# A change to a kernel

A Trainium2 kernel in Tile for eight cores. Each change is traced through the code before it is run; then its result is given, and at the end why.

## The inputs

From the reference program:

~~~python
D_MODEL = 1024
BATCH = 1
SEQ = 512
DEPTH = 1
HEAD_DIM = 64
D_MIX = D_MODEL
NSA_WIDTH = D_MIX // 2
NSA_HEADS = NSA_WIDTH // HEAD_DIM
NSA_KV_HEADS = 2
NSA_GQA = NSA_HEADS // NSA_KV_HEADS
KV_WIDTH = NSA_KV_HEADS * HEAD_DIM
CMP_BLOCK = 32
CMP_STRIDE = 16
CMP_HIDDEN = 2 * HEAD_DIM
SEL_BLOCK = 64
SEL_TOPK = 16
WINDOW = 512
Q_BLOCK = 64
N_BRANCH = 3
RWKV_WIDTH = D_MIX - NSA_WIDTH
RWKV_HEADS = RWKV_WIDTH // HEAD_DIM
DECAY_LORA = 64
AAA_LORA = 64
GATE_LORA = 128
D_FF = 4 * D_MODEL
RMS_EPS = 1e-6
GN_EPS = HEAD_DIM * 1e-5
NEG_BIG = -1e30
FORCED_SCORE = 1e6
NSA_SIZES = (NSA_WIDTH,) + (KV_WIDTH,) * 6 + (NSA_HEADS * N_BRANCH,)
RWKV_SIZES = (RWKV_WIDTH,) * 3 + (DECAY_LORA, AAA_LORA, GATE_LORA)
NSA_COLS = sum(NSA_SIZES)
RWKV_COLS = sum(RWKV_SIZES)
D_IN_PROJ = NSA_COLS + RWKV_COLS
kernel_name = 'hybrid_nsa_rwkv7_layer'
_first_inputs = setup_float32
_narrow_inputs = setup_float32
~~~

The reference program's inputs, by name, type and shape, before any split over the cores:

~~~text
x: bfloat16 [1, 512, 1024]
ln_mix_g: bfloat16 [1, 1024]
w_in: bfloat16 [1, 1024, 3096]
nsa_gate_b: bfloat16 [1, 24]
q_norm_g: bfloat16 [1, 64]
kc_norm_g: bfloat16 [1, 64]
ks_norm_g: bfloat16 [1, 64]
kw_norm_g: bfloat16 [1, 64]
cmp_k_pos: bfloat16 [1, 32, 64]
cmp_k_w1: bfloat16 [1, 2048, 128]
cmp_k_w2: bfloat16 [1, 128, 64]
cmp_v_pos: bfloat16 [1, 32, 64]
cmp_v_w1: bfloat16 [1, 2048, 128]
cmp_v_w2: bfloat16 [1, 128, 64]
rwkv_mu: bfloat16 [1, 1792]
rwkv_w0: bfloat16 [1, 512]
rwkv_w2: bfloat16 [1, 64, 512]
rwkv_a0: bfloat16 [1, 512]
rwkv_a2: bfloat16 [1, 64, 512]
rwkv_g2: bfloat16 [1, 128, 512]
rwkv_k_k: bfloat16 [1, 512]
rwkv_k_a: bfloat16 [1, 512]
rwkv_r_k: bfloat16 [1, 8, 64]
rwkv_lnx_w: bfloat16 [1, 512]
rwkv_lnx_b: bfloat16 [1, 512]
w_out: bfloat16 [1, 1024, 1024]
ln_ffn_g: bfloat16 [1, 1024]
w_ff1: bfloat16 [1, 1024, 4096]
w_ff2: bfloat16 [1, 4096, 1024]
~~~

## The kernel

This version passes the check below. Parts that the changes do not touch are left out, as marked.

~~~python
import numpy as np
import ml_dtypes
import concourse.bass as bass
from concourse import mybir
F32 = mybir.dt.float32
BF = mybir.dt.bfloat16
AF = mybir.ActivationFunctionType
OP = mybir.AluOpType
AX = mybir.AxisListType
T = 512
D = 1024
C1 = -0.5 * float(np.exp(-0.5))
NEG = -1.0e30
EIGHT = ("core_a", "core_b", "hbm")
def input_shard_spec():
    return {
        "nsa_gate_b": (None, EIGHT),
        "rwkv_w0": (None, EIGHT),
        "rwkv_a0": (None, EIGHT),
        "rwkv_w2": (None, None, EIGHT),
        "rwkv_a2": (None, None, EIGHT),
        "rwkv_g2": (None, None, EIGHT),
# ... lines 23 to 32 left out
    ident = np.eye(128)
# ... lines 34 to 53 left out
    full = np.zeros((8, 128, 512 + 128), np.float32)
# ... lines 55 to 59 left out
def kernel(tc, ins, outs):
# ... lines 61 to 75 left out
    ):
        def bank(tag, bufs, dt=F32, p=128, f=512):
            return ps.tile([p, f], dt, name=tag, tag=tag, bufs=bufs)
        def mm(**kw):
            return bank("mm", 4, **kw)
        def cb(**kw):
            return bank("cb", 4, **kw)
        cst = keep.tile([128, 1152], BF, name="cst")
        tab = keep.tile([128, 640], F32, name="tab")
        valid = keep.tile([128, 4, 32], BF, name="valid")
        ident = cst[:, 0:128]
# ... lines 87 to 93 left out
        wo = keep.tile([128, 8, 1024], BF, name="wo")
        f1 = keep.tile([128, 8, 2048], BF, name="f1")
        f2 = keep.tile([128, 16, 1024], BF, name="f2")
        xres = keep.tile([128, 1024], BF, name="xres")
        mine = keep.tile([128, 4, 2, 128], BF, name="mine")
        va = keep.tile([128, 8], F32, name="va")
        vec = keep.tile([128, 46], F32, name="vec")
        eps = keep.tile([128, 4], F32, name="eps")
        zer = keep.tile([128, 128], BF, name="zer")
        nc.gpsimd.memset(zer[:], 0.0)
        onesb = keep.tile([128, 4], BF, name="onesb")
        nc.gpsimd.memset(onesb[:], 1.0)
        onesf = keep.tile([128, 64], F32, name="onesf")
# ... lines 107 to 113 left out
        warm = sb.tile([128, 512], BF, name="warm", tag="sqy")
        nc.gpsimd.memset(warm[:], 0.5)
        xt_ = [pr.tile([128, 1024], BF, name="x", tag="x", bufs=4) for _ in range(4)]
        xd = ins["x"][0].rearrange("(t p) d -> p t d", p=128)
        gbc = pr.tile([128, 1024], BF, name="gbc")
        wi = ins["w_in"][0].rearrange("(k p) c -> p k c", p=128)
        w_lo = pr.tile([128, 8, 128], BF, name="w_lo")
        w_xg = pr.tile([128, 8, 128], BF, name="w_xg")
        w_kq = pr.tile([128, 8, 2, 64], BF, name="w_kq")
        w_vr = pr.tile([128, 8, 2, 64], BF, name="w_vr")
        w_ks = sb.tile([128, 8, 2, 64], BF, name="w_ks")
        w_kv = sb.tile([128, 8, 2, 64], BF, name="w_kv")
        w_tm = sb.tile([128, 8, 131], BF, name="w_tm")
        R0 = 1304
        ra = pr.tile([8, 128], BF, name="ra")
        rb_ = sb.tile([46, 128], BF, name="rb")
# ... lines 130 to 152 left out
        w2d = sb.tile([128, 2, 64], BF, name="w2d")
        nc.gpsimd.dma_start(out=w2d[0:64, 0, :], in_=ins["rwkv_w2"][0])
        nc.gpsimd.dma_start(out=w2d[64:128, 0, :], in_=ins["rwkv_a2"][0])
        g2 = sb.tile([128, 64], BF, name="g2")
# ... lines 157 to 162 left out
        cw1 = sb.tile([128, 2, 16, 128], BF, name="cw1")
        cw2 = sb.tile([128, 2, 64], BF, name="cw2")
        for j, kv in enumerate("kv"):
            dma(out=cw1[:, j], in_=ins[f"cmp_{kv}_w1"][0].rearrange("(a p) c -> p a c", p=128))
            dma(out=cw2[:, j], in_=ins[f"cmp_{kv}_w2"][0])
        dma(out=tab[:], in_=tab_d[bass.ds(pid, 1), :, :].rearrange("a p c -> (a p) c"))
        dma(out=valid[:], in_=val_d[:, :].rearrange("p (t n) -> p t n", t=4))
        gb = sb.tile([128, 3], BF, name="gb")
        dma(out=gb[:], in_=ins["nsa_gate_b"][0:1, :].broadcast_to([128, 3]))
        dma(out=wo[0:64], in_=ins["w_out"][0, 0:512].rearrange("(r p) c -> p r c", p=64))
        dma(out=wo[64:128], in_=ins["w_out"][0, 512:1024].rearrange("(r p) c -> p r c", p=64))
# ... lines 174 to 180 left out
        ss = sb.tile([128, 4], F32, name="ss")
        rsd = sb.tile([128, 4], F32, name="rsd")
        xT = sb.tile([128, 8, 512], BF, name="xT")
        junk = pr.tile([128, 1024], BF, name="junk", bufs=1)
        ENG = mybir.EngineType
        b13 = []
        def proj_tiles2(p, parts, toks):
            for o, ws in parts:
                for t in toks:
                    i = t % 2
                    for k in range(8):
                        for p0, w in ws:
                            m = w.shape[-1]
                            nc.tensor.matmul(p[p0 : p0 + m, o + i * 128 : o + i * 128 + 128], lhsT=w[:, k, :], rhs=xT[:, k, t * 128 : t * 128 + 128], start=(k == 0), stop=(k == 7))
        def proj13(hf, toks):
            proj_tiles2(b13[hf], ((0, [(0, w_lo)]), (256, [(0, w_kq[:].rearrange("p k a c -> p k (a c)"))])), toks)
        region = tc.manual_schedule(engines={ENG.PE, ENG.Activation, ENG.DVE, ENG.Pool})
        region.__enter__()
# ... lines 199 to 206 left out
        nc.gpsimd.tensor_copy(w2d[:, 1, :], w2d[:, 0, :])
        b13.append(mm())
        b13.append(mm())
        for t in range(4):
            pt = cb(dt=BF, f=1024)
            for k in range(8):
                nc.tensor.transpose(pt[:, k * 128 : k * 128 + 128], xt_[t][:, k * 128 : k * 128 + 128], ident)
            if t < 2:
                for _ in range(2):
                    nc.tensor.matmul(pwm[:], lhsT=xt_[t][:, 0:128], rhs=xt_[t][:, 0:512], start=True, stop=True)
            ptv = pt[:].rearrange("p (k c) -> p k c", k=8)
            if t == 3:
                nc.vector.tensor_copy(xT[:, :, t * 128 : t * 128 + 128], ptv)
            else:
                nc.scalar.copy(xT[:, :, t * 128 : t * 128 + 128], ptv)
            if t == 2:
                proj13(0, (0,))
        pv = cb(dt=BF, f=64)
        nc.tensor.transpose(pv[:, 0:8], ra[:], ident[0:8, 0:8])
        nc.vector.tensor_copy(va[:], pv[:, 0:8])
        omu = keep.tile([128, 4], F32, name="omu")
        nc.vector.tensor_scalar(out=omu[:], in0=va[:, 0:4], scalar1=-1.0, scalar2=1.0, op0=OP.mult, op1=OP.add)
        gs = keep.tile([128, 4], F32, name="gs")
# ... lines 230 to 232 left out
        hb = keep.tile([128, 2], F32, name="hb")
# ... lines 234 to 238 left out
        def rdma(**kw):
            i1 = nc.gpsimd.dma_start(**kw)
            tc.add_manual_dep(i1.ins, last_pow.ins.name, nosync(), reason="after the norms")
# ... lines 242 to 251 left out
        for nm, pool in (("z3", pr), ("z4", pr), ("z1", sb), ("z2", sb)):
            zs[nm] = pool.tile([128, 512], F32, name=nm)
        bnd = pr.tile([128, 4], F32, name="bnd")
        def shift_mix(p, n0, n, rows, j, nm, prev=None):
            z = zs[nm][rows]
            nc.scalar.activation(z[:, n0 : n0 + n], p, AF.Identity, scale=omu[rows, j : j + 1])
            nc.vector.scalar_tensor_tensor(out=z[:, n0 + 1 : n0 + n], in0=p[:, 0 : n - 1], scalar=va[rows, j : j + 1], in1=z[:, n0 + 1 : n0 + n], op0=OP.mult, op1=OP.add)
            if prev is not None:
                nc.vector.scalar_tensor_tensor(out=z[:, n0 : n0 + 1], in0=prev, scalar=va[rows, j : j + 1], in1=z[:, n0 : n0 + 1], op0=OP.mult, op1=OP.add)
            return z[:, n0 : n0 + n]
        f32t = lambda nm, p=128, pool=pr: pool.tile([p, 512], F32, name=nm)
        lo = pr.tile([128, 512], BF, name="lo")
        thw, tha, e2, ea = (f32t(n) for n in ("thw", "tha", "e2", "ea"))
        gf, tg_ = tha, zs["z4"]
        sg = sb.tile([128, 512], BF, name="sg")
        ones = pr.tile([128, 256], F32, name="ones")
        nc.gpsimd.memset(ones[:], 1.0)
        Ls = pr.tile([128, 513], F32, name="Ls")
        nc.gpsimd.memset(Ls[:, 0:1], 0.0)
        wst = sb.tile([64, 4], F32, name="wst")
        sqk = pr.tile([128, 512], BF, name="sqk")
        ssk = pr.tile([128, 4], F32, name="ssk")
        rsk = pr.tile([128, 4], F32, name="rsk")
        bk = sb.tile([128, 4, 128], BF, name="bk")
        ar = sb.tile([128, 4, 2, 128], BF, name="ar")
        vb = pr.tile([128, 512], BF, name="vb")
        vt = sb.tile([128, 4, 64], BF, name="vt")
        bkt = sb.tile([128, 4, 128], BF, name="bkt")
        tanhs = []
        c4 = lambda ap: ap.rearrange("p (c t) -> p c t", t=128)
        def window(ap, n):
            return bass.AP(tensor=ap.tensor, offset=ap.offset, ap=[list(ap.ap[0]), [128, 2], [1, n]])
        d1 = pr.tile([128, 4, 129], F32, name="d1")
        qf = sb.tile([128, 512], F32, name="qf")
        def head_a(hf):
            s = 256 * hf
            hs = slice(s, s + 256)
            cs = slice(2 * hf, 2 * hf + 2)
            pb_ = b13[hf]
            if hf == 0:
                nc.vector.tensor_copy(bnd[:, 0:1], pb_[:, 255:256])
                nc.vector.tensor_copy(bnd[0:64, 1:2], pb_[0:64, 511:512])
            z3 = shift_mix(pb_[:, 0:256], s, 256, slice(0, 128), 2, "z3", bnd[:, 0:1] if hf else None)
            tanhs.append(nc.scalar.activation(lo[0:64, hs], z3[0:64], AF.Tanh))
            nc.vector.tensor_copy(lo[64:128, hs], z3[64:128])
            z1 = shift_mix(pb_[0:64, 256:512], s, 256, slice(0, 64), 0, "z1", bnd[0:64, 1:2] if hf else None)
            nc.scalar.activation(sqk[0:64, hs], z1, AF.Square, scale=va[0:64, 4:5])
            nc.gpsimd.tensor_copy(zs["z1"][64:128, hs], z1)
            pwa, pab = cb(), cb()
            nc.tensor.matmul(pwa[:, 0:256], lhsT=w2d[0:64].rearrange("p a c -> p (a c)"), rhs=lo[0:64, hs], start=True, stop=True)
            nc.tensor.matmul(pab[:, 0:256], lhsT=w2d[64:128].rearrange("p a c -> p (a c)"), rhs=lo[64:128, hs], start=True, stop=True)
            tanhs.append(nc.scalar.activation(thw[:, hs], pwa[:, 0:256], AF.Tanh, scale=0.5, bias=hb[:, 0:1]))
            tanhs.append(nc.scalar.activation(tha[:, hs], pab[:, 0:256], AF.Tanh, scale=0.5, bias=hb[:, 1:2]))
            nc.scalar.copy(qf[64:128, hs], pb_[64:128, 256:512])
        def head_a2(hf):
            s = 256 * hf
            cs = slice(2 * hf, 2 * hf + 2)
            psk = cb()
            for i in range(2):
                nc.tensor.matmul(psk[:, i : i + 1], lhsT=sqk[0:64, s + i * 128 : s + i * 128 + 128], rhs=pairones[0:64, 0:1], start=True, stop=True)
            nc.vector.tensor_scalar(out=ssk[:, cs], in0=psk[:, 0:2], scalar1=1e-24, scalar2=None, op0=OP.max)
            nc.gpsimd.tensor_tensor(out=rsk[:, cs], in0=ssk[:, cs], in1=eps[:, 2:4], op=OP.pow)
        prks = {}
        def head_b1(hf):
            s = 256 * hf
            hs = slice(s, s + 256)
            cs = slice(2 * hf, 2 * hf + 2)
            z1 = zs["z1"][:, hs]
            dg = pr.tile([128, 2, 128], F32, name="dg", bufs=2)
            nc.vector.tensor_scalar(out=dg[:, 0, :], in0=ident, scalar1=rsk[:, 2 * hf : 2 * hf + 1], scalar2=None, op0=OP.mult)
            nc.scalar.activation(dg[:, 1, :], ident, AF.Identity, scale=rsk[:, 2 * hf + 1 : 2 * hf + 2])
            prk = cb()
            nc.tensor.matmul(prk[0:64, 0:256], lhsT=onesf[:], rhs=dg[:].rearrange("p a t -> p (a t)"), start=True, stop=True)
            prks[hf] = prk
        def head_b2(hf):
            s = 256 * hf
            hs = slice(s, s + 256)
            cs = slice(2 * hf, 2 * hf + 2)
            z1 = zs["z1"][:, hs]
            prk = prks[hf]
            nc.vector.tensor_tensor_scan(out=Ls[:, 1 + s : 257 + s], data0=thw[:, hs], data1=ones[:], initial=Ls[:, s : s + 1] if hf else 0.0, op0=OP.add, op1=OP.add)
            mid = c4(Ls[:, 1 + s : 257 + s])[:, :, 63:64]
            nc.vector.tensor_tensor(out=d1[:, cs, :], in0=window(Ls[:, s : s + 257], 129), in1=mid.broadcast_to([128, 2, 129]), op=OP.subtract)
            nc.scalar.activation(e2[:, hs], d1[:, cs, 1:129], AF.Exp, scale=-C1)
            nc.scalar.activation(ea[0:64, hs], d1[0:64, cs, 0:128], AF.Exp, scale=C1)
            nc.scalar.activation(ea[64:128, hs], d1[64:128, cs, 1:129], AF.Exp, scale=C1)
            nc.gpsimd.tensor_scalar(out=gf[:, hs], in0=tha[:, hs], scalar1=gs[:, 0:1], scalar2=gs[:, 1:2], op0=OP.mult, op1=OP.add)
            nc.vector.tensor_tensor(out=gf[:, hs], in0=gf[:, hs], in1=e2[:, hs], op=OP.mult)
            nc.vector.scalar_tensor_tensor(out=z1[0:64], in0=z1[0:64], scalar=va[0:64, 4:5], in1=prk[0:64, 0:256], op0=OP.mult, op1=OP.mult)
            nc.vector.tensor_tensor(out=bk[:, cs], in0=c4(z1), in1=c4(gf[:, hs]), op=OP.mult)
            nc.vector.scalar_tensor_tensor(out=ar[0:64, cs, 0, :], in0=c4(z1[0:64]), scalar=-1.0, in1=c4(ea[0:64, hs]), op0=OP.mult, op1=OP.mult)
            nc.vector.tensor_copy(ar[64:128, cs, 0, :], ar[0:64, cs, 0, :])
        def r_part(hf):
            s = 256 * hf
            hs = slice(s, s + 256)
            cs = slice(2 * hf, 2 * hf + 2)
            z2 = zs["z2"][:, hs]
            nc.vector.tensor_tensor(out=ar[64:128, cs, 1, :], in0=c4(z2[64:128]), in1=c4(ea[64:128, hs]), op=OP.mult)
            nc.scalar.copy(ar[0:64, cs, 1, :], ar[64:128, cs, 1, :])
        i64 = ident[0:64, 0:64]
        v2 = lambda ap: ap.rearrange("p (c a) -> p c a", c=2)
        def evac(dst, src, eng):
            if eng == 0:
                nc.vector.tensor_copy(dst, src)
            else:
                nc.scalar.copy(dst, src)
        class H:
            pass
        hv = [H(), H()]
        def tl(name, *shape):
            tag = {"ee20": "q40", "ee21": "q41", "ee40": "q80", "ee41": "q81", "ee0": "q20", "ee1": "q21", "xa10": "s10", "xa11": "s11", "xa20": "s20", "xa21": "s21", "xa30": "s30", "xa31": "s31"}.get(name, name)
            return md.tile([128, *shape], BF, name=name, tag=tag)
        sqn = {"q2": 0, "q4": 1, "q8": 0, "ee2": 0, "ee4": 1}
        def squares(h, src, name, want=(0, 1)):
            dst = tl(name + str(h.i), 2, 2, 128)
            p = cb()
            for i in range(2):
                for a in want:
                    nc.tensor.matmul(p[:, i * 256 + a * 128 : i * 256 + a * 128 + 128], lhsT=src(i, 1 - a), rhs=src(i, a), start=True, stop=True)
            pv_ = p[:].rearrange("p (c a t) -> p c a t", c=2, a=2)
            if len(want) == 2:
                evac(dst[:], pv_, (sqn[name] + h.i + 1) % 2)
            else:
                evac(dst[:, :, want[0], :], pv_[:, :, want[0], :], (sqn[name] + h.i + 1) % 2)
            return dst
        def apply(h, lhs, rhs, name, add=True):
            dst = tl(name + str(h.i), 2, 128)
            p = cb()
            for i in range(2):
                o = p[:, i * 128 : i * 128 + 128]
                nc.tensor.matmul(o, lhsT=lhs(i), rhs=rhs[:, i], start=True, stop=True)
            pv_ = p[:, 0:256].rearrange("p (c t) -> p c t", c=2)
            if add:
                nc.vector.tensor_tensor(out=dst[:], in0=pv_, in1=rhs[:], op=OP.add)
            else:
                nc.vector.tensor_copy(dst[:], pv_)
            return dst
        def s_pre(h):
            pt = cb()
            for i in range(2):
                c = 2 * h.i + i
                nc.tensor.matmul(pt[:, 128 + i * 128 : 256 + i * 128], lhsT=bk[:, c, :], rhs=ident, start=True, stop=True)
                nc.tensor.matmul(pt[:, i * 64 : i * 64 + 64], lhsT=vb[0:64, c * 128 : c * 128 + 128], rhs=center[0:64, 0:64], start=True, stop=True)
            cs = slice(2 * h.i, 2 * h.i + 2)
            nc.scalar.copy(vt[:, cs], v2(pt[:, 0:128]))
            nc.scalar.copy(bkt[:, cs], v2(pt[:, 128:384]))
        def s_mats(h):
            h.dd, h.oo, h.ak, h.rk, h.rb = (tl(n + str(h.i), 2, k * 128) for n, k in (("dd", 2), ("oo", 1), ("ak", 1), ("rk", 1), ("rb", 1)))
            pA = cb()
            for i in range(2):
                c = 2 * h.i + i
                nc.tensor.matmul(pA[:, i * 128 : i * 128 + 128], lhsT=bk[0:64, c], rhs=ar[0:64, c, 0], start=True, stop=True)
                nc.tensor.matmul(pA[:, 256 + i * 128 : 384 + i * 128], lhsT=ar[0:64, c, 0], rhs=bk[0:64, c], start=True, stop=True)
            nc.vector.tensor_tensor(out=h.dd[:].rearrange("p a (c t) -> p a c t", c=2), in0=pA[:].rearrange("p (a c t) -> p a c t", a=2, c=2), in1=m_dd.rearrange("p (a t) -> p a t", a=2).unsqueeze(2).broadcast_to([128, 2, 2, 128]), op=OP.mult)
            nc.scalar.copy(h.oo[:], v2(pA[:, 256:512]))
            nc.gpsimd.tensor_tensor(out=h.oo[:], in0=h.oo[:], in1=m_off.unsqueeze(1).broadcast_to([128, 2, 128]), op=OP.mult)
        def s_mats2(h):
            pB, pC = cb(), cb()
            for i in range(2):
                c = 2 * h.i + i
                nc.tensor.matmul(pB[:, i * 256 : i * 256 + 256], lhsT=bk[64:128, c], rhs=ar[64:128, c].rearrange("p a t -> p (a t)"), start=True, stop=True)
                nc.tensor.matmul(pC[:, i * 128 : i * 128 + 128], lhsT=bk[0:64, c], rhs=ar[0:64, c, 1], start=True, stop=True)
            raw = md.tile([128, 3, 2, 128], BF, name="raw", bufs=1)
            nc.scalar.copy(raw[:, 0:2], pB[:].rearrange("p (c a t) -> p a c t", c=2, a=2))
            nc.scalar.copy(raw[:, 2], v2(pC[:, 0:256]))
            bc = lambda m: m.unsqueeze(1).broadcast_to([128, 2, 128])
            nc.gpsimd.tensor_tensor(out=h.ak[:], in0=raw[:, 0], in1=bc(m_us), op=OP.mult)
            nc.gpsimd.tensor_tensor(out=h.rb[:], in0=raw[:, 2], in1=bc(m_ui), op=OP.mult)
            nc.gpsimd.tensor_tensor(out=h.rk[:], in0=raw[:, 1], in1=bc(m_ui), op=OP.mult)
        def s_q2(h):
            h.q2 = squares(h, lambda i, a: h.dd[:, 1 - a, i * 128 : i * 128 + 128], "q2")
            h.s1 = tl("s1" + str(h.i), 2, 128)
            nc.gpsimd.tensor_tensor(out=h.s1[:], in0=v2(h.dd[:, 0]), in1=ident.unsqueeze(1).broadcast_to([128, 2, 128]), op=OP.add)
        def s_xr(h):
            h.xr = tl("xr" + str(h.i), 2, 128)
            p = cb()
            for i in range(2):
                c = 2 * h.i + i
                nc.tensor.matmul(p[:, i * 128 : i * 128 + 64], lhsT=ar[0:64, c, 0], rhs=i64, start=True, stop=True)
                nc.tensor.matmul(p[:, i * 128 + 64 : i * 128 + 128], lhsT=h.ak[:, i], rhs=vt[:, c], start=True, stop=True)
            nc.scalar.copy(h.xr[:], v2(p[:, 0:256]))
        def s_q4(h):
            h.q4 = squares(h, lambda i, a: h.q2[:, i, a], "q4")
            h.s2 = apply(h, lambda i: h.q2[:, i, 0], h.s1, "s2")
        def s_q8(h):
            h.q8 = squares(h, lambda i, a: h.q4[:, i, a], "q8", want=(0,))
            h.s3 = apply(h, lambda i: h.q4[:, i, 0], h.s2, "s3")
        def s_s4(h):
            h.s4 = apply(h, lambda i: h.q8[:, i, 0], h.s3, "s4")
        def s_ee(h):
            h.ee = tl("ee" + str(h.i), 2, 2, 128)
            p = cb()
            for i in range(2):
                nc.tensor.matmul(p[:, i * 256 : i * 256 + 128], lhsT=h.s4[:, i], rhs=h.oo[:, i], start=True, stop=True)
                nc.tensor.matmul(p[:, i * 256 + 128 : i * 256 + 256], lhsT=h.oo[:, i], rhs=h.s4[:, i], start=True, stop=True)
            evac(h.ee[:], p[:].rearrange("p (c a t) -> p c a t", c=2, a=2), h.i)
            h.x1 = apply(h, lambda i: h.s4[:, i], h.xr, "xa1", add=False)
        def s_ee2(h):
            h.ee2 = squares(h, lambda i, a: h.ee[:, i, a], "ee2")
            h.x2 = apply(h, lambda i: h.ee[:, i, 1], h.x1, "xa2")
        def s_ee4(h):
            h.ee4 = squares(h, lambda i, a: h.ee2[:, i, a], "ee4", want=(1,))
            h.x3 = apply(h, lambda i: h.ee2[:, i, 1], h.x2, "xa3")
        def s_xf(h):
            h.xf = apply(h, lambda i: h.ee4[:, i, 1], h.x3, "xa4")
        qt = md.tile([64, 4, 128], BF, name="qt")
        hw = md.tile([64, 3, 64], F32, name="hw")
        gt = md.tile([64, 2, 64], BF, name="gt")
        ms = md.tile([64, 4, 64], BF, name="ms")
        def s_state(h):
            cset = (0, 1) if h.i == 0 else (2,)
            pG = cb()
            for n_, c in enumerate(cset):
                i = c - 2 * h.i
                o = pG[0:64, n_ * 64 : n_ * 64 + 64]
                nc.tensor.matmul(o, lhsT=bkt[:, c, 0:64], rhs=h.xf[:, i, 64:128], start=True, stop=False)
                nc.tensor.matmul(o, lhsT=bkt[:, c, 64:128], rhs=vt[:, c], start=False, stop=True)
                if c > 0:
                    o = pG[0:64, 128:192]
                    nc.tensor.matmul(o, lhsT=h.xf[:, i, 0:64], rhs=bkt[:, c, 0:64], start=True, stop=False)
                    nc.tensor.matmul(o, lhsT=i64, rhs=i64, start=False, stop=True)
            nc.scalar.copy(gt[:, h.i], pG[0:64, 128:192])
            n = len(cset)
            c0 = cset[0]
            nc.vector.tensor_tensor(out=hw[:, c0 : c0 + n], in0=pG[0:64, 0 : n * 64].rearrange("p (c v) -> p c v", c=n), in1=wst[:, c0 : c0 + n].unsqueeze(2).broadcast_to([64, n, 64]), op=OP.mult)
            if h.i == 0:
                nc.vector.tensor_copy(ms[:, 1], hw[:, 0])
            pQ = cb()
            for i in range(2):
                c = 2 * h.i + i
                o = pQ[0:64, i * 128 : i * 128 + 128]
                nc.tensor.matmul(o, lhsT=h.xf[:, i, 0:64], rhs=h.rb[:, i], start=True, stop=False)
                nc.tensor.matmul(o, lhsT=i64, rhs=ar[0:64, c, 1], start=False, stop=True)
            nc.scalar.copy(qt[:, 2 * h.i : 2 * h.i + 2], v2(pQ[0:64, 0:256]))
        def s_state2(h):
            c = 1 + h.i
            pm = cb()
            nc.tensor.matmul(pm[0:64, 0:64], lhsT=gt[:, c - 1], rhs=ms[:, c], start=True, stop=True)
            nc.vector.scalar_tensor_tensor(out=ms[:, c + 1], in0=pm[0:64, 0:64], scalar=wst[:, c : c + 1], in1=hw[:, c], op0=OP.mult, op1=OP.add)
        gg = md.tile([64, 512], F32, name="gg", tag="w_ks")
        gw = md.tile([64, 512], F32, name="gw", tag="gbc")
        rk = md.tile([128, 512], BF, name="rk", tag="vb")
        bv = md.tile([64, 512], F32, name="bv", tag="e2")
        sqy = md.tile([128, 512], BF, name="sqy", tag="sqy")
        rsy = md.tile([64, 512], F32, name="rsy", tag="junk")
        z2 = zs["z2"]
        def s_gate():
            pg = cb()
            nc.tensor.matmul(pg[0:64, :], lhsT=g2[:], rhs=sg[:], start=True, stop=True)
            nc.scalar.copy(gg[:], pg[0:64, :])
            nc.gpsimd.tensor_tensor(out=c4(rk[64:128]), in0=ar[64:128, :, 1, :], in1=bk[64:128], op=OP.mult)
            pb = cb()
            nc.tensor.matmul(pb[0:64, :], lhsT=rkm[64:128], rhs=rk[64:128], start=True, stop=True)
            nc.vector.tensor_tensor(out=bv[:], in0=pb[0:64, :], in1=z2[0:64], op=OP.mult)
            nc.gpsimd.tensor_scalar(out=bv[:], in0=bv[:], scalar1=vec[0:64, 1:2], scalar2=None, op0=OP.add)
            nc.gpsimd.tensor_tensor(out=bv[:], in0=bv[:], in1=gg[:], op=OP.mult)
            nc.gpsimd.tensor_scalar(out=gw[:], in0=gg[:], scalar1=vec[0:64, 0:1], scalar2=None, op0=OP.mult)
        def s_out(h):
            hs = slice(256 * h.i, 256 * h.i + 256)
            cs = slice(2 * h.i, 2 * h.i + 2)
            pY = cb()
            for i in range(2):
                c = 2 * h.i + i
                o = pY[0:64, i * 128 : i * 128 + 128]
                nc.tensor.matmul(o, lhsT=vt[:, c], rhs=h.rk[:, i], start=True, stop=False)
                nc.tensor.matmul(o, lhsT=h.xf[:, i, 64:128], rhs=h.rb[:, i], start=False, stop=(c == 0))
                if c > 0:
                    nc.tensor.matmul(o, lhsT=ms[:, c], rhs=qt[:, c], start=False, stop=True)
            nc.scalar.activation(sqy[0:64, hs], pY[0:64, 0:256], AF.Square)
            nc.vector.tensor_tensor(out=gw[:, hs], in0=pY[0:64, 0:256], in1=gw[:, hs], op=OP.mult)
        def s_out2(h):
            hs = slice(256 * h.i, 256 * h.i + 256)
            cs = slice(2 * h.i, 2 * h.i + 2)
            pvr = cb()
            nc.tensor.matmul(pvr[0:64, 0:256], lhsT=pairmean[0:64, 0:64], rhs=sqy[0:64, hs], start=True, stop=True)
            rsqrt_into(rsy[:, hs], pvr[0:64, 0:256], eps[0:64, 1:2])
            nc.vector.tensor_tensor(out=rsy[:, hs], in0=rsy[:, hs], in1=gw[:, hs], op=OP.mult)
            nc.vector.tensor_tensor(out=mine[64:128, cs, 0, :], in0=c4(rsy[:, hs]), in1=c4(bv[:, hs]), op=OP.add)
            nc.vector.tensor_copy(mine[64:128, cs, 1, :], mine[64:128, cs, 0, :])
        hv[0].i, hv[1].i = 0, 1
        h0, h1 = hv
        wv = lambda w: w[:].rearrange("p k a c -> p k (a c)")
        fillers = []
        def fill(n):
            for _ in range(n):
                if fillers:
                    fillers.pop(0)()
        def drain_to(mark):
            while mark not in done and fillers:
                fillers.pop(0)()
        done = set()
        late = {}
        def rsqrt_into(dst, src, bias, scale=1.0):
            i1 = nc.scalar.activation(dst, src, AF.Ln, scale=scale, bias=bias)
            tc.add_manual_dep(i1.ins, pre.ins.name, nosync(), reason="table order")
            nc.scalar.activation(dst, dst, AF.Exp, scale=-0.5)
        def add_project(w, after, mark):
            box = []
            def step(k):
                if k == 0:
                    box.append(mm())
                p = box[0]
                nc.tensor.matmul(p[:], lhsT=w[:, k, :], rhs=xT[:, k, :], start=(k == 0), stop=(k == 7))
                if k == 7:
                    late[mark] = lambda: after(p)
                    done.add(mark)
            fillers.extend((lambda k=k: step(k)) for k in range(8))
        kf = sb.tile([128, 512], F32, name="kf", tag="z3")
        kcs = md.tile([128, 2, 8, 34], BF, name="kcs")
        vsw = sb.tile([128, 4, 128], BF, name="vsw")
        gl = sb.tile([128, 4, 3], F32, name="gl")
        def after_ks(p):
            nc.scalar.copy(kf[:], p[:])
        def after_vr(p):
            shift_mix(p[:], 0, 512, slice(0, 128), 1, "z2")
            nc.gpsimd.tensor_copy(vb[0:64, :], zs["z2"][0:64])
        def after_kv(p):
            for j in range(2):
                src = p[64 * j : 64 * j + 64].rearrange("p (n a u) -> p u a n", a=8, u=2)
                nc.scalar.copy(kcs[0:64, j, :, 1:33], src[:, 0])
                nc.vector.tensor_copy(kcs[64:128, j, :, 1:33], src[:, 1])
        def after_xg(p):
            shift_mix(p[:], 0, 512, slice(0, 128), 3, "z4")
            z4 = zs["z4"]
            nc.vector.tensor_scalar(out=z4[:], in0=z4[:], scalar1=-1.0, scalar2=80.0, op0=OP.mult, op1=OP.min)
            nc.scalar.activation(z4[:], z4[:], AF.Exp)
            nc.scalar.activation(z4[:], z4[:], AF.Ln, bias=1.0)
            nc.scalar.activation(sg[:], z4[:], AF.Exp, scale=-1.0)
        def add_values():
            box = {}
            def step(t, k0):
                if t % 2 == 0 and k0 == 0:
                    box[t // 2] = mm()
                p = box[t // 2]
                o = p[:, (t % 2) * 131 : (t % 2) * 131 + 131]
                for k in (k0, k0 + 1):
                    nc.tensor.matmul(o, lhsT=xT[:, k, t * 128 : t * 128 + 128], rhs=w_tm[:, k, :], start=(k == 0), stop=(k == 7))
                if t % 2 and k0 == 6:
                    pv_ = p[:, 0:262].rearrange("p (t n) -> p t n", t=2)
                    ts_ = slice(t - 1, t + 1)
                    nc.scalar.copy(vsw[:, ts_], pv_[:, :, 0:128])
                    nc.vector.tensor_tensor(out=gl[:, ts_], in0=pv_[:, :, 128:131], in1=gb[:].unsqueeze(1).broadcast_to([128, 2, 3]), op=OP.add)
                    if t == 3:
                        nc.vector.tensor_scalar(out=gl[:], in0=gl[:], scalar1=-40.0, scalar2=None, op0=OP.max)
                        nc.scalar.activation(gl[:], gl[:], AF.Exp, scale=-1.0)
                        nc.vector.tensor_scalar(out=gl[:], in0=gl[:], scalar1=1.0, scalar2=None, op0=OP.add)
            fillers.extend((lambda t=t, k=k: step(t, k)) for t in range(4) for k in range(0, 8, 2))
        nrm = {}
        def norm_sq(p, rows, name):
            sq = sb.tile([128, 512], BF, name=name + "_sq", tag={"qn": "lo", "kn": "kn_sq"}[name])
            nc.gpsimd.tensor_tensor(out=sq[rows], in0=p[rows], in1=p[rows], op=OP.mult)
            nrm[name] = sq
        def head_norm(p, rows, gvec, name):
            sq = nrm[name]
            pm_ = mm()
            nc.tensor.matmul(pm_[rows], lhsT=pairmean[rows, rows], rhs=sq[rows], start=True, stop=True)
            rs = sb.tile([128, 512], F32, name=name + "_rs", tag={"qn": "w_kq", "kn": "w_lo"}[name])
            rsqrt_into(rs[rows], pm_[rows], eps[rows, 0:1])
            o = sb.tile([128, 512], BF, name=name)
            nc.vector.scalar_tensor_tensor(out=o[rows], in0=p[rows], scalar=gvec[rows], in1=rs[rows], op0=OP.mult, op1=OP.mult)
            return o
        pe_region = tc.manual_schedule(engines={ENG.PE})
        pe_region.__enter__()
        upper, full = slice(64, 128), slice(0, 128)
        head_a(0)
        add_project(wv(w_ks), after_ks, "ks")
        fill(4)
        head_a2(0)
        fill(2)
        head_a(1)
        fill(2)
        head_b1(0)
        head_b2(0)
        add_project(wv(w_vr), after_vr, "vr")
        fill(4)
        head_a2(1)
        pre = nc.scalar.preload_act_table_set("natural_log_exp_and_others")
        for ti in tanhs:
            tc.add_manual_dep(pre.ins, ti.ins.name, nosync(), reason="table order")
        late["ks"]()
        norm_sq(qf, upper, "qn")
        fill(4)
        s_mats(h0)
        add_values()
        fill(2)
        head_b1(1)
        head_b2(1)
        fill(2)
        s_q2(h0)
        late["vr"]()
        fill(2)
        pv = mm(dt=BF, f=64)
        nc.tensor.transpose(pv[:, 0:46], rb_[:], ident[0:46, 0:46])
        nc.scalar.copy(vec[:], pv[:, 0:46])
        pv4 = vec[:, 14:46].rearrange("p (j u a) -> p u j a", j=2, u=2)
        nc.gpsimd.tensor_copy(kcs[:, :, :, 0], pv4[:, 0])
        nc.gpsimd.tensor_copy(kcs[:, :, :, 33], pv4[:, 1])
        gq = keep.tile([128, 1], F32, name="gq")
        nc.gpsimd.tensor_scalar(out=gq[:], in0=vec[:, 3:4], scalar1=0.125, scalar2=None, op0=OP.mult)
        rkm = keep.tile([128, 64], BF, name="rkm")
        nc.gpsimd.tensor_copy(rkm[:], vec[:, 2:3].broadcast_to([128, 64]))
        s_mats(h1)
        r_part(0)
        norm_sq(kf, full, "kn")
        r_part(1)
        fill(2)
        s_q4(h0)
        fill(2)
        s_q2(h1)
        fill(2)
        qn = head_norm(qf, upper, gq[:, 0:1], "qn")
        nc.scalar.copy(qn[0:64], qn[64:128])
        s_pre(h0)
        s_q8(h0)
        fill(2)
        kn = head_norm(kf, full, vec[:, 4:5], "kn")
        s_q4(h1)
        s_mats2(h0)
        fill(2)
        s_s4(h0)
        add_project(wv(w_kv), after_kv, "kv")
        add_project(w_xg[:], after_xg, "xg")
        fill(2)
        hy = md.tile([128, 2, 31], F32, name="hy")
        hh = md.tile([128, 2, 31], BF, name="hh")
        vcm = md.tile([32, 64], BF, name="vcm")
        sqc = md.tile([64, 31], BF, name="sqc")
        rsc = md.tile([64, 31], F32, name="rsc")
        kcn = md.tile([64, 32], BF, name="kcn")
        hx = md.tile([128, 2, 31], F32, name="hx")
        hb2 = md.tile([128, 2], F32, name="hb2")
        cbx = {}
        def add_compress():
            def step(j, a0):
                if j == 0 and a0 == 0:
                    cbx["ph"] = mm()
                    nc.tensor.matmul(cbx["ph"][:, 0:66], lhsT=zer[:], rhs=cst[:, 0:66], start=True, stop=False)
                ph = cbx["ph"]
                for a in range(a0, a0 + 4):
                    u = 0 if a < 8 else 1
                    nc.tensor.matmul(ph[:, j * 33 + u : j * 33 + u + 32], lhsT=cw1[:, j, a, :], rhs=kcs[:, j, a % 8, 2 * u : 2 * u + 32], start=False, stop=(j == 1 and a == 15))
            fillers.extend((lambda j=j, a=a: step(j, a)) for j in range(2) for a in range(0, 16, 4))
        def compress_gelu():
            ph = cbx["ph"]
            phv = ph[:, 0:66].rearrange("p (j n) -> p j n", j=2)
            nc.scalar.copy(hb2[:], phv[:, :, 0])
            nc.vector.tensor_tensor(out=hb2[:], in0=phv[:, :, 32], in1=hb2[:], op=OP.add)
            nc.vector.tensor_tensor(out=hx[:], in0=phv[:, :, 1:32], in1=hb2[:].unsqueeze(2).broadcast_to([128, 2, 31]), op=OP.add)
            nc.vector.tensor_tensor(out=hy[:], in0=hx[:], in1=hx[:], op=OP.mult)
            nc.vector.tensor_scalar(out=hy[:], in0=hy[:], scalar1=0.044715, scalar2=1.0, op0=OP.mult, op1=OP.add)
            nc.vector.scalar_tensor_tensor(out=hy[:], in0=hy[:], scalar=-2.0 * float(np.sqrt(2.0 / np.pi)), in1=hx[:], op0=OP.mult, op1=OP.mult)
            nc.vector.tensor_scalar(out=hy[:], in0=hy[:], scalar1=60.0, scalar2=None, op0=OP.min)
            nc.scalar.activation(hy[:], hy[:], AF.Exp)
            nc.vector.tensor_scalar(out=hy[:], in0=hy[:], scalar1=1.0, scalar2=None, op0=OP.add)
            nc.vector.reciprocal(hy[:], hy[:])
            nc.vector.tensor_tensor(out=hh[:], in0=hx[:], in1=hy[:], op=OP.mult)
        def compress_b():
            ph = cbx["ph"]
            pk, pk2 = ph[:, 128:256], ph[:, 256:320]
            nc.tensor.matmul(pk[0:64, 0:31], lhsT=cw2[:, 0], rhs=hh[:, 0], start=True, stop=True)
            nc.tensor.matmul(pk[0:31, 64:128], lhsT=hh[:, 1], rhs=cw2[:, 1], start=True, stop=True)
            nc.scalar.copy(vcm[0:31], pk[0:31, 64:128])
            nc.scalar.activation(sqc[:], pk[0:64, 0:31], AF.Square)
        def compress_c():
            ph = cbx["ph"]
            pk, pk2 = ph[:, 128:256], ph[:, 256:320]
            nc.tensor.matmul(pk2[0:64, 0:31], lhsT=pairmean[0:64, 0:64], rhs=sqc[:], start=True, stop=True)
            rsqrt_into(rsc[:], pk2[0:64, 0:31], eps[0:64, 0:1])
            nc.gpsimd.memset(kcn[:], 0.0)
            nc.vector.scalar_tensor_tensor(out=kcn[:, 0:31], in0=pk[0:64, 0:31], scalar=vec[0:64, 5:6], in1=rsc[:], op0=OP.mult, op1=OP.mult)
        den = md.tile([128, 4, 3], F32, name="den")
        wg = md.tile([128, 4, 3], F32, name="wg")
# ... lines 724 to 726 left out
        def unit_a(t, b):
            n = 128 * (t + 1)
            h0 = b * 64
            pS = mm()
            nc.tensor.matmul(pS[:, 0:n], lhsT=qn[h0 : h0 + 64, t * 128 : t * 128 + 128], rhs=kn[h0 : h0 + 64, 0:n], start=True, stop=True)
            sS = md.tile([128, 512], F32, name="sS", tag="x", bufs=4)
            nm = md.tile([128, 1], F32, name="nm", bufs=4)
            nc.vector.tensor_tensor_reduce(out=sS[:, 0:n], in0=pS[:, 0:n], in1=tab[:, 512 - n : 512], scale=-1.0, scalar=3.0e38, op0=OP.add, op1=OP.min, accum_out=nm[:])
            pe = md.tile([128, 512], BF, name="pe", bufs=4)
            wc = wg[:, t, b + 1 : b + 2]
            nc.scalar.activation(pe[:, 0:n], sS[:, 0:n], AF.Exp, scale=-1.0, bias=nm[:], accum_out=den[:, t, b + 1 : b + 2])
            nc.vector.tensor_tensor(out=wc, in0=den[:, t, b + 1 : b + 2], in1=gl[:, t, b + 1 : b + 2], op=OP.mult)
            nc.vector.reciprocal(wc, wc)
            nc.vector.tensor_scalar(out=pe[:, 0:n], in0=pe[:, 0:n], scalar1=wc, scalar2=None, op0=OP.mult)
            pes[(t, b)] = pe
        def unit_b(t, b):
            pe = pes[(t, b)]
            n = 128 * (t + 1)
            h0 = b * 64
            pT = cb(dt=BF, f=1024)
            for j in range(t + 1):
                nc.tensor.transpose(pT[:, j * 128 : j * 128 + 128], pe[:, j * 128 : j * 128 + 128], ident)
            pTs = md.tile([128, 512], BF, name="pTs", bufs=2)
            evac(pTs[:, 0:n], pT[:, 0:n], 1 - b)
            for j in range(t + 1):
                nc.tensor.matmul(pO[0:64, t * 128 : t * 128 + 128], lhsT=vsw[:, j, h0 : h0 + 64], rhs=pTs[:, j * 128 : j * 128 + 128], start=False, stop=False)
        def cmp_attn():
            psc = cb()
            for t in range(4):
                nc.tensor.matmul(psc[:, t * 32 : t * 32 + 32], lhsT=qn[0:64, t * 128 : t * 128 + 128], rhs=kcn[:], start=True, stop=True)
            sc = md.tile([128, 4, 32], F32, name="sc")
            nc.vector.tensor_tensor(out=sc[:], in0=psc[:, 0:128].rearrange("p (t n) -> p t n", t=4), in1=tab[:, 512:640].rearrange("p (t n) -> p t n", t=4), op=OP.add)
            mx = md.tile([128, 4], F32, name="mx")
            nc.vector.tensor_reduce(out=mx[:], in_=sc[:], axis=AX.X, op=OP.max)
            nc.vector.tensor_tensor(out=sc[:], in0=sc[:], in1=mx[:].unsqueeze(2).broadcast_to([128, 4, 32]), op=OP.subtract)
            nc.scalar.activation(sc[:], sc[:], AF.Exp)
            nc.vector.tensor_reduce(out=den[:, :, 0], in_=sc[:, :, 0:31], axis=AX.X, op=OP.add)
            nc.vector.tensor_tensor(out=wg[:, :, 0], in0=den[:, :, 0], in1=gl[:, :, 0], op=OP.mult)
            nc.vector.reciprocal(wg[:, :, 0], wg[:, :, 0])
            nc.vector.tensor_tensor(out=sc[:], in0=sc[:], in1=valid[:], op=OP.mult)
            pc = md.tile([128, 4, 32], BF, name="pc")
            nc.vector.tensor_tensor(out=pc[:], in0=sc[:], in1=wg[:, :, 0:1].broadcast_to([128, 4, 32]), op=OP.mult)
            cbx["pc"] = pc
        def cmp_attn2():
            pc = cbx["pc"]
            pct = cb(dt=BF, f=1024)
            for t in range(4):
                nc.tensor.transpose(pct[0:32, t * 128 : t * 128 + 128], pc[:, t, :], ident)
            pcs = md.tile([128, 512], BF, name="pcs", tag="sqk")
            nc.scalar.copy(pcs[0:32], pct[0:32, 0:512])
            cbx["pcs"] = pcs
        def cmp_attn3():
            pcs = cbx["pcs"]
            for t in range(4):
                nc.tensor.matmul(pO[0:64, t * 128 : t * 128 + 128], lhsT=vcm[0:31], rhs=pcs[0:31, t * 128 : t * 128 + 128], start=False, stop=(t == 3))
        U = [(3, 0), (3, 1), (2, 0), (2, 1), (1, 0), (1, 1), (0, 0), (0, 1)]
        pipe = [("a", 0), ("a", 1), ("a", 2), ("b", 0), ("a", 3), ("b", 1), ("a", 4), ("b", 2), ("a", 5), ("b", 3), ("a", 6), ("b", 4), ("a", 7), ("b", 5), ("b", 6), ("b", 7)]
        def att(n=1):
            for _ in range(n):
                if pipe:
                    k, u = pipe.pop(0)
                    (unit_a if k == "a" else unit_b)(*U[u])
        s_q8(h1)
        s_pre(h1)
        fill(2)
        s_xr(h0)
        s_ee(h0)
        att()
        fill(2)
        s_s4(h1)
        s_mats2(h1)
        fill(2)
        late["kv"]()
        add_compress()
        s_ee2(h0)
        att()
        fill(2)
        s_xr(h1)
        s_ee(h1)
        fill(2)
        att()
        s_ee4(h0)
        fill(2)
        s_ee2(h1)
        drain_to("xg")
        late["xg"]()
        att()
        s_xf(h0)
        fill(2)
        att()
        for c in range(3):
            a, b = Ls[0:64, c * 128 + 64 : c * 128 + 65], Ls[0:64, c * 128 + 192 : c * 128 + 193]
            nc.vector.tensor_tensor(out=wst[:, c : c + 1], in0=b, in1=a, op=OP.subtract)
        nc.scalar.activation(wst[:, 0:3], wst[:, 0:3], AF.Exp, scale=C1)
        s_ee4(h1)
        fill(2)
        att()
        s_state(h0)
        fill(2)
        att()
        s_xf(h1)
        s_state2(h0)
        drain_to("never")
        compress_gelu()
        att()
        s_state(h1)
        s_gate()
        att()
        s_out(h0)
        compress_b()
        att()
        s_state2(h1)
        att()
        s_out2(h0)
        compress_c()
        att()
        s_out(h1)
        att()
        cmp_attn()
        att()
        s_out2(h1)
        att()
        cmp_attn2()
        att(9)
        cmp_attn3()
        pe_region.__exit__(None, None, None)
        nc.scalar.copy(mine[0:64, :, 0, :], c4(pO[0:64, :]))
        nc.vector.tensor_copy(mine[0:64, :, 1, :], c4(pO[0:64, :]))
        front_cm.__exit__(None, None, None)
        with tc.sbuf_pool(name="late", bufs=1, reuse_waits="tile") as lt:
            yr = lt.tile([128, 8, 128], BF, name="yr")
            with tc.collective(replica_groups=G8, shared_outs=[yr[:]], sems=1) as cc:
                (recv,) = cc.sems
                n = cc.remote_dma_broadcast_einops(yr[:], mine[:].rearrange("p a b t -> p (a b) t"), remote_sem=recv, rearrange="R p S f -> S p R f")
                cc.wait_inc(recv, n, acquire=[yr[:]])
            x1t = lt.tile([128, 8, 128], BF, name="x1t")
            x1b = lt.tile([128, 8, 128], BF, name="x1b")
            sqx = lt.tile([128, 8, 128], BF, name="sqx")
            x1h = lt.tile([128, 1024], F32, name="x1h")
            sx = lt.tile([128, 4], F32, name="sx")
            for h in range(2):
                p = mm()
                for m in range(4):
                    ms_ = slice((4 * h + m) * 128, (4 * h + m) * 128 + 128)
                    o = p[:, m * 128 : m * 128 + 128]
                    for r in range(8):
                        nc.tensor.matmul(o, lhsT=wo[:, r, ms_], rhs=yr[:, r, :], start=(r == 0), stop=False)
                    nc.tensor.matmul(o, lhsT=xres[:, ms_], rhs=ident, start=False, stop=True)
                m4 = slice(4 * h, 4 * h + 4)
                nc.vector.tensor_tensor(out=x1t[:, m4], in0=c4(p[:]), in1=vec[:, 6 + 4 * h : 10 + 4 * h].unsqueeze(2).broadcast_to([128, 4, 128]), op=OP.mult)
                nc.scalar.copy(x1b[:, m4], c4(p[:]))
                nc.scalar.activation(sqx[:, m4], c4(p[:]), AF.Square)
            hid = lt.tile([128, 16, 128], BF, name="hid")
            for m4 in range(4):
# ... lines 881 to 885 left out
                rl = lt.tile([128, 512], F32, name="rl", bufs=2)
                nc.scalar.activation(rl[:], p[:], AF.Relu)
                nc.vector.tensor_tensor(out=hid[:, m4 * 4 : m4 * 4 + 4, :], in0=c4(rl[:]), in1=c4(p[:]), op=OP.mult)
                if m4 == 0:
                    pt = cb(dt=BF, f=1024)
                    for k in range(8):
                        nc.tensor.transpose(pt[:, k * 128 : k * 128 + 128], x1b[:, k, :], ident)
                    nc.scalar.mul(x1h[:], pt[:], 0.5)
                    pss = cb()
# ... lines 895 to 898 left out
            NP, W = 4, 256
            part = lt.tile([128, NP, W], BF, name="part")
            every = lt.tile([128, NP, 8, W], BF, name="every")
            fin = lt.tile([128, NP, 4, W], BF, name="fin")
# ... lines 903 to 917 left out
~~~

## The check

Each version is built for the chip and then run in the instruction-level simulator with its race detector on. The run must end, and the outputs must be finite and agree with the reference within bounds. A version can fail by a data race, a semaphore race, a deadlock, NaN or inf, wrong values, a read of memory that it has not written, or a refusal by the build. The simulator fills memory that was never written with NaN and refuses most reads of bytes that still belong to an earlier tile. Tile gives a tile its slot at its first write; tiles of one tag take their slots in the order in which the code first writes them, while other ready work may be reordered; a deadlock over slots is found when the kernel is built. The race detector takes semaphore waits and drains, with what follows from them, as order. Queue order serves between TensorE's matmuls and transposes, except in the row-tile case below; on another engine it does not order a compute instruction's write after an earlier compute instruction's read, whatever the distance. It also counts as data races, when nothing orders them, two engines on one PSUM bank and 32-partition quadrant, reads included; two matmuls from different row tiles of one tiling mode into one bank and quadrant; and two Pool instructions in which different Q7 cores both read or both write the same 16 partitions, the cores being counted from each operand's start partition. A wait on an engine's compute instruction covers its earlier compute instructions. Most reads of SBUF or PSUM bytes last written under another tensor's name are refused, padding included.

## Change 1, to the kernel above

~~~diff
--- before.py
+++ after.py
@@ -302,7 +302,6 @@
             nc.tensor.matmul(pab[:, 0:256], lhsT=w2d[64:128].rearrange("p a c -> p (a c)"), rhs=lo[64:128, hs], start=True, stop=True)
             tanhs.append(nc.scalar.activation(thw[:, hs], pwa[:, 0:256], AF.Tanh, scale=0.5, bias=hb[:, 0:1]))
             tanhs.append(nc.scalar.activation(tha[:, hs], pab[:, 0:256], AF.Tanh, scale=0.5, bias=hb[:, 1:2]))
-            nc.scalar.copy(qf[64:128, hs], pb_[64:128, 256:512])
         def head_a2(hf):
             s = 256 * hf
             cs = slice(2 * hf, 2 * hf + 2)
@@ -318,8 +317,7 @@
             cs = slice(2 * hf, 2 * hf + 2)
             z1 = zs["z1"][:, hs]
             dg = pr.tile([128, 2, 128], F32, name="dg", bufs=2)
-            nc.vector.tensor_scalar(out=dg[:, 0, :], in0=ident, scalar1=rsk[:, 2 * hf : 2 * hf + 1], scalar2=None, op0=OP.mult)
-            nc.scalar.activation(dg[:, 1, :], ident, AF.Identity, scale=rsk[:, 2 * hf + 1 : 2 * hf + 2])
+            nc.vector.tensor_tensor(out=dg[:], in0=ident.unsqueeze(1).broadcast_to([128, 2, 128]), in1=rsk[:, cs].unsqueeze(2).broadcast_to([128, 2, 128]), op=OP.mult)
             prk = cb()
             nc.tensor.matmul(prk[0:64, 0:256], lhsT=onesf[:], rhs=dg[:].rearrange("p a t -> p (a t)"), start=True, stop=True)
             prks[hf] = prk
@@ -615,30 +613,34 @@
         upper, full = slice(64, 128), slice(0, 128)
         head_a(0)
         add_project(wv(w_ks), after_ks, "ks")
+        add_project(wv(w_vr), after_vr, "vr")
+        add_values()
+        add_project(wv(w_kv), after_kv, "kv")
+        add_project(w_xg[:], after_xg, "xg")
         fill(4)
         head_a2(0)
         fill(2)
         head_a(1)
-        fill(2)
+        fill(3)
         head_b1(0)
         head_b2(0)
-        add_project(wv(w_vr), after_vr, "vr")
-        fill(4)
+        fill(2)
         head_a2(1)
         pre = nc.scalar.preload_act_table_set("natural_log_exp_and_others")
         for ti in tanhs:
             tc.add_manual_dep(pre.ins, ti.ins.name, nosync(), reason="table order")
-        late["ks"]()
-        norm_sq(qf, upper, "qn")
-        fill(4)
-        s_mats(h0)
-        add_values()
-        fill(2)
+        fill(5)
         head_b1(1)
         head_b2(1)
-        fill(2)
+        late["ks"]()
+        for hf in range(2):
+            nc.scalar.copy(qf[64:128, 256 * hf : 256 * hf + 256], b13[hf][64:128, 256:512])
+        s_mats(h0)
+        norm_sq(kf, full, "kn")
+        norm_sq(qf, upper, "qn")
+        late["vr"]()
+        fill(4)
         s_q2(h0)
-        late["vr"]()
         fill(2)
         pv = mm(dt=BF, f=64)
         nc.tensor.transpose(pv[:, 0:46], rb_[:], ident[0:46, 0:46])
@@ -651,27 +653,23 @@
         rkm = keep.tile([128, 64], BF, name="rkm")
         nc.gpsimd.tensor_copy(rkm[:], vec[:, 2:3].broadcast_to([128, 64]))
         s_mats(h1)
+        fill(2)
+        kn = head_norm(kf, full, vec[:, 4:5], "kn")
         r_part(0)
-        norm_sq(kf, full, "kn")
         r_part(1)
-        fill(2)
         s_q4(h0)
         fill(2)
         s_q2(h1)
-        fill(2)
         qn = head_norm(qf, upper, gq[:, 0:1], "qn")
-        nc.scalar.copy(qn[0:64], qn[64:128])
+        nc.gpsimd.tensor_copy(qn[0:64], qn[64:128])
+        fill(2)
         s_pre(h0)
         s_q8(h0)
         fill(2)
-        kn = head_norm(kf, full, vec[:, 4:5], "kn")
         s_q4(h1)
+        fill(2)
         s_mats2(h0)
-        fill(2)
         s_s4(h0)
-        add_project(wv(w_kv), after_kv, "kv")
-        add_project(w_xg[:], after_xg, "xg")
-        fill(2)
         hy = md.tile([128, 2, 31], F32, name="hy")
         hh = md.tile([128, 2, 31], BF, name="hh")
         vcm = md.tile([32, 64], BF, name="vcm")
@@ -787,63 +785,64 @@
                     k, u = pipe.pop(0)
                     (unit_a if k == "a" else unit_b)(*U[u])
         s_q8(h1)
+        att()
+        fill(2)
         s_pre(h1)
-        fill(2)
         s_xr(h0)
         s_ee(h0)
         att()
         fill(2)
         s_s4(h1)
+        att()
+        drain_to("kv")
+        late["kv"]()
+        fill(2)
         s_mats2(h1)
-        fill(2)
-        late["kv"]()
-        add_compress()
         s_ee2(h0)
         att()
         fill(2)
         s_xr(h1)
         s_ee(h1)
-        fill(2)
-        att()
+        att()
+        fill(2)
         s_ee4(h0)
-        fill(2)
-        s_ee2(h1)
+        att()
         drain_to("xg")
         late["xg"]()
-        att()
+        add_compress()
+        s_ee2(h1)
+        att()
+        fill(2)
         s_xf(h0)
-        fill(2)
-        att()
+        att()
+        fill(2)
         for c in range(3):
             a, b = Ls[0:64, c * 128 + 64 : c * 128 + 65], Ls[0:64, c * 128 + 192 : c * 128 + 193]
             nc.vector.tensor_tensor(out=wst[:, c : c + 1], in0=b, in1=a, op=OP.subtract)
         nc.scalar.activation(wst[:, 0:3], wst[:, 0:3], AF.Exp, scale=C1)
         s_ee4(h1)
-        fill(2)
-        att()
+        att()
+        fill(2)
         s_state(h0)
-        fill(2)
-        att()
+        att()
+        fill(2)
         s_xf(h1)
         s_state2(h0)
-        drain_to("never")
         compress_gelu()
         att()
         s_state(h1)
+        att()
         s_gate()
+        compress_b()
         att()
         s_out(h0)
-        compress_b()
-        att()
         s_state2(h1)
         att()
+        compress_c()
         s_out2(h0)
-        compress_c()
-        att()
         s_out(h1)
         att()
         cmp_attn()
-        att()
         s_out2(h1)
         att()
         cmp_attn2()
~~~

### Trace

1. The hunks, in order.
- `head_a`: the ACT copy of `pb_[64:128, 256:512]` into `qf` is removed.
- `head_b1`: two ops (DVE, ACT) that wrote `dg` become one DVE `tensor_tensor` with broadcasts of `ident` and `rsk[:, cs]`.
- Main sequence, first part: all five filler groups (ks, vr, values, kv, xg) are queued at once, the fill counts change, `late["ks"]` and `late["vr"]` move, and the `qf` copies from `b13[hf]` now follow `head_b2(1)`. This touches the `mm` banks, `kf`, `qf`, and the `lo` and `kn_sq` tags.
- Second part: `kn` is normed before `qn`, and the `qn[0:64]` copy goes from ACT to Pool.
- Last part: `att()` calls, `late["kv"]`, `late["xg"]`, `add_compress`, `compress_b` and `compress_c` move. `drain_to("never")` goes.

2. Filler arithmetic. The queue holds ks 1-8, vr 9-16, values 17-32 (four per token block), kv 33-40, xg 41-48. The running total is 4, 6, 9 (before `head_b1(0)`), 11, 16 (before `head_b1(1)`). `late["ks"]` needs 8 and finds 16. `late["vr"]` needs 16 and finds exactly 16, since `fill(5)` pops steps 12 to 16 and step 16 has `k == 7`, which sets `late[mark]`. No KeyError arises.

3. The total goes on: 20, 22 (after `s_q2(h0)`), 24 (after `s_mats(h1)`), 26, 28, 30, 32 (after `s_q4(h1)`). Step 32 is `t == 3, k0 == 6`, so `vsw[:, 2:4]` and the last three ops on `gl` are traced there. The first `att()` follows `s_q8(h1)`; it is `unit_a(3, 0)` and reads `gl[:, 3, 1:2]`, `qn[0:64]`, `kn[0:64]`. Is `gl` finished by then? Yes, with nothing to spare: 32 of 32.

4. Next 34, 36, then `drain_to("kv")` to 40 and `late["kv"]()`; then 42, 44, 46, `drain_to("xg")` to 48 and `late["xg"]()`. `add_compress()` follows with eight steps. The question is whether dropping `drain_to("never")` leaves `ph` unfinished at `compress_gelu`. The fills after `s_ee2(h1)`, `s_xf(h0)`, `s_ee4(h1)` and `s_state(h0)` take 2, 4, 6, 8. Step 8 is `j == 1`, `a` from 12 to 15, carrying the `stop`. `ph` is complete before `nc.scalar.copy(hb2[:], phv[:, :, 0])`, and `kcs[..., 1:33]` is written by `late["kv"]` before any compress step reads it.

5. `att()` count: single calls after `s_q8(h1)`, `s_ee(h0)`, `s_s4(h1)`, `s_ee2(h0)`, `s_ee(h1)`, `s_ee4(h0)`, `s_ee2(h1)`, `s_xf(h0)`, `s_ee4(h1)`, `s_state(h0)` make 10; after `compress_gelu`, `s_state(h1)`, `compress_b`, `s_state2(h1)`, `s_out(h1)`, `s_out2(h1)` make 16. `pipe` has 16 entries. `att(9)` finds nothing, and `cmp_attn3` still issues the closing `stop` on `pO` last.

6. `mm` slots, four of them, PE in program order. `b13[0]`, `b13[1]`, ks, then vr at filler 9: now the `b13` tiles are still live, because the `qf` copies come after filler 16. That makes four live tiles, which fits. `pwm` lies in lines left out; if it took an `mm` slot, its last printed use is at `t < 2`. Could filler 17 (values, fifth tile) hang? Before it the code traces `late["ks"]` (reads ks), both `qf` copies (last reads of `b13`) and `late["vr"]`. Those readers need only PE work up to filler 16 and `head_a`, so every holder can be freed without a later matmul. Even a missing slot at filler 9 would be freed by ACT copies that depend on no vr matmul.

7. Later `mm` tiles: values0 (fillers 17-24), `pv` after 22, kn's `pm_` after 24, values1 at 25, qn's `pm_` after 26, then `pS`, kv (33-40), xg (41-48), `ph`. kv is read before xg starts, and xg before `ph` starts; each `pS` is read at once by `tensor_tensor_reduce`. `pO` is created in the left-out lines, but even counted here at most three or four are live together.

8. `cb` tiles: the reordered stages each evacuate in their own function, except `prk`, used in the `head_b2` next to its `head_b1`. `s_mats2` takes two. No stretch exceeds three, or four with `pO`.

9. New `dg` write: `ident.unsqueeze(1)` broadcast gives [128, 2, 128]; `rsk[:, cs].unsqueeze(2)` broadcast gives the same. Both SBUF inputs start at partition 0, so the quadrant hazard that the Trainium skill describes on its VectorE page (two SBUF inputs starting in different quadrants) does not apply. `dg[:, i, j]` is `ident[:, j] * rsk[:, 2*hf + i]`, the old value. `rsk[:, cs]` is written by `head_a2(hf)` beforehand in both trips, and bf16 with fp32 operands in one `tensor_tensor` gives fp32 results here.

10. `qf`: rows 64:128, columns 0-255 and 256-511, come from `b13[0]` and `b13[1]` columns 256:512. Was either bank overwritten in between? `b13` is only read in `head_a`, and its tiles cannot be released before these copies. `norm_sq(qf, upper, "qn")` follows the copies and reads only rows 64:128. Its tile has tag `lo`, whose last readers are the `pwa` and `pab` matmuls of `head_a(1)`, already issued.

11. `kn` first: `norm_sq(kf, ...)` follows `late["ks"]`; `vec[:, 4:5]` comes from the `pv` copy, traced before `head_norm(kf, ...)`. `kn_rs` has tag `w_lo`, `qn_rs` tag `w_kq`; their weights were last read by the `proj13` matmuls. `gq` precedes `qn`.

12. `nc.gpsimd.tensor_copy(qn[0:64], qn[64:128])`: SBUF to SBUF, so Pool's lack of a PSUM port is no obstacle. Does it clash between Q7 cores? Counted from each operand's start, core 0 reads 64-79 and writes 0-15. The source was written by the DVE `scalar_tensor_tensor`; no other Pool instruction reads or writes `qn`, which rules out shared bytes only. The two adjacent `norm_sq` calls do count cores differently on rows 64-127 (full against upper); one touches `kf` and `kn_sq`, the other `qf` and the `lo` slot, but disjoint bytes do not clear this pair: it needs an order between the two, which is left to Tile. Tile puts waits from DVE to Pool and from Pool to the matmuls that read `qn[0:64]`.

13. Chain order of the solver stages. `s_mats2(h1)` precedes `s_xr(h1)`, which needs `h.ak`; `s_pre(h1)` supplies `vt` before it. `r_part` precedes both `s_mats2`, and `late["vr"]` precedes `r_part`. Shared slots: `ee` over `q2` is written after `s_q4`; `ee2` over `q4` and `xa3` over `s3` come after `s_q8` and `s_s4`, for both halves. `wst` is set before `s_state(h0)`.

14. Tail: `s_gate` comes after `late["xg"]` (writes `sg`) and before `s_out(h0)` (uses `gw`). `rk` has tag `vb`, last read by `s_pre(h1)`. `s_state2(h1)` writes `ms[:, 3]` before `s_out(h1)`. `compress_b` follows `hh`; `compress_c` writes `kcn` before `cmp_attn`. In `ph`, columns 128:320 are written after the accumulation group closed and after the gelu reads, which Tile orders by bank.

15. Weighing: no fault is found. The riskiest new access is the late read of `b13[hf][64:128, 256:512]` with vr already holding a fourth `mm` bank; it is closed by both copies standing before `late["vr"]()` and `fill(4)`, so the fifth tile finds free banks. The removed drain is closed by the count 8 of 8. The change is expected to pass.

Verdict before the run: it passes the check (chance of passing: 88 in 100).

### Result

The version passed the check.

## Why change 1 passed

A near version read memory that it had not written, or went out of bounds:

~~~text
concourse.bass_interp.WorkerFailure: Worker process crashed during simulation: 1 (exit code 1), 2 (exit code 1), 3 (exit code 1), 4 (exit code 1), 5 (exit code 1), 6 (exit code 1), 7 (exit code 1), 8 (exit code 1)
Worker 1 raised RuntimeError: Attempt to read data for sbuf tensor kcs_402 (id: 82) accessed memory that's partially uninitialized
(The other workers' errors are in this exception's `raised`, and on stderr.)
~~~

From that version to this one:

~~~diff
--- before.py
+++ after.py
@@ -795,5 +795,6 @@
         s_s4(h1)
         att()
-        late["kv"]() if "kv" in late else None
+        drain_to("kv")
+        late["kv"]()
         fill(2)
         s_mats2(h1)
~~~

The near version broke at the compressed-attention input. `kcs[..., 1:33]` is written only by `after_kv`, and only when `late["kv"]()` is called. The entry `late["kv"]` exists only after filler step 40, the kv step with `k == 7`.

Counting the fills of the changed kernel gives 4, 6, 9, 11, 16, 20, 22, 24, 26, 28, 30, 32, 34, 36 before that call. `drain_to("kv")` pops the four missing steps, so the call runs and `kcs` is filled. `add_compress()`, queued after `drain_to("xg")`, reads it later.

The near version had `late["kv"]() if "kv" in late else None`. At 36 of 40 the name was absent, so the call was silently skipped. No other printed line calls it, so only columns 0 and 33 of `kcs`, copied from `pv4`, were written. The message, "sbuf tensor kcs_402 ... partially uninitialized", fits exactly that.

The rule, that a read of memory never written can fail the check, as the near version's read of `kcs` did, comes from the check and the message; the count comes from the code. The removal of `drain_to("never")` is covered too: four fills of 2 cover all 8 compress steps before `compress_gelu()`.

On a chip. No chip run of this version is shown, and a pass in the simulator leaves that open.

The trace in hindsight. The forecast was right. Step 4 decided it: 36, then `drain_to("kv")` to 40, then `late["kv"]()`, with `kcs[..., 1:33]` written before any compress read. The near run confirms that the count falls short without the drain. The att count of 16, the 16 of 16 for vr and the 8 of 8 for compress recount correctly.

Step 15 ranked the late `b13` read as the riskiest access, whereas the near version failed at the kv drain. Step 6 on `pwm`, step 7 on `pO` and step 11, which takes the `sb` tags `w_lo` and `w_kq` as the slots of `pr` tiles, rest on left-out lines. The pass settles, for the simulator, the doubts over `mm` slots and the Pool copy of `qn`.

To carry over. When deferred matmul steps are requeued and their fill counts change, count the steps popped before each deferred evacuation call, and where the count falls short check that the call is forced by a drain rather than skipped when its mark is missing.
